# A change to a kernel

A Trainium2 kernel in Tile. Each change is traced through the code before it is run; then its result is given, and at the end why.

## The inputs

From the reference program:

~~~python
D_MODEL = 1024
BATCH = 1
SEQ = 256
DEPTH = 1
DEC_BATCH = 1
DEC_SEQ = 1024
PAST_LEN = 512
GRID_W = 64
D_BRANCH = 512
D_POOL = D_BRANCH
POOL_WINDOWS = (2, 4, 8, 16)
N_POOL_GROUPS = 4
POOL_GROUP = D_POOL // N_POOL_GROUPS
D_SGU = D_BRANCH
N_SGU_GROUPS = 4
SGU_GROUP = D_SGU // N_SGU_GROUPS
CHUNK = 128
D_MLSTM = D_BRANCH
N_MLSTM_HEADS = 4
HEAD_DIM = D_MLSTM // N_MLSTM_HEADS
MLSTM_CHUNK = 64
N_BRANCH = 3
D_FF = 4 * D_MODEL
EPS = 1e-6
IN_WIDTHS = (D_POOL, D_SGU, D_SGU, D_MLSTM, D_MLSTM, D_MLSTM, D_MLSTM, 4 * N_MLSTM_HEADS)
D_IN = D_POOL + 2 * D_SGU + 4 * D_MLSTM + 4 * N_MLSTM_HEADS + N_BRANCH * D_MODEL
kernel_name = "hybrid_pool_sgu_mlstm_diffusion_step"
_drawn_inputs = setup_inputs
def setup_inputs(seed: int = 0) -> dict:
    key = jax.random.key(seed)
    ks = jax.random.split(key, 25)
    f32 = jnp.float32
    H, Dh, D = N_MLSTM_HEADS, HEAD_DIM, D_MODEL
    def nrm(k, shape, s):
        return jax.random.normal(k, shape, f32) * s
    f_bias = 3.0 + 3.0 * jnp.linspace(0.0, 1.0, H, dtype=f32)
    b_i = nrm(ks[12], (DEPTH, 2 * H), 0.1)
    b_f = jnp.tile(f_bias, 2)[None, :] + nrm(ks[13], (DEPTH, 2 * H), 0.1)
    return {
        "x_prompt": nrm(ks[0], (BATCH, SEQ, D), 1.0),
        "x_sample": nrm(ks[1], (DEC_BATCH, DEC_SEQ, D), 1.0),
        "state_C": nrm(ks[2], (DEC_BATCH, DEPTH, 2, H, Dh, Dh), 0.1),
        "state_n": nrm(ks[3], (DEC_BATCH, DEPTH, 2, H, Dh), 0.1),
        "state_m": 1.0 + nrm(ks[4], (DEC_BATCH, DEPTH, 2, H), 0.5),
        "c": nrm(ks[5], (DEC_BATCH, D), 1.0),
        "c_ctx": nrm(ks[6], (D,), 1.0),
        "w_ada": nrm(ks[7], (DEPTH, D, 6 * D), 0.5 * D ** -0.5),
        "b_ada": nrm(ks[8], (DEPTH, 6 * D), 0.01),
        "g_norm1": 1.0 + nrm(ks[9], (DEPTH, D), 0.05),
        "g_norm2": 1.0 + nrm(ks[10], (DEPTH, D), 0.05),
        "w_in": nrm(ks[11], (DEPTH, D, D_IN), D ** -0.5),
        "b_gates": jnp.concatenate([b_i, b_f], axis=-1),
        "w_pool": nrm(ks[14], (DEPTH, N_POOL_GROUPS, POOL_GROUP, POOL_GROUP), POOL_GROUP ** -0.5),
        "pool_scale": 1.0 + nrm(ks[15], (DEPTH, D_POOL), 0.1),
        "g_sgu": 1.0 + nrm(ks[16], (DEPTH, D_SGU), 0.05),
        "w_sgu": nrm(ks[17], (DEPTH, N_SGU_GROUPS, CHUNK, CHUNK), CHUNK ** -0.5),
        "b_sgu": 1.0 + nrm(ks[18], (DEPTH, N_SGU_GROUPS, CHUNK), 0.1),
        "g_mlstm": 1.0 + nrm(ks[19], (DEPTH, D_MLSTM), 0.05),
        "w_branch": nrm(ks[20], (DEPTH, N_BRANCH, D_BRANCH, D), D_BRANCH ** -0.5),
        "w_out": nrm(ks[21], (DEPTH, D, D), D ** -0.5),
        "w_ff1": nrm(ks[22], (DEPTH, D, D_FF), D ** -0.5),
        "w_ff2": nrm(ks[23], (DEPTH, D_FF, D), D_FF ** -0.5),
        "g_final": 1.0 + nrm(ks[24], (D,), 0.05),
    }
def setup_inputs(seed=0):
    import zlib
    import numpy as np
    out = dict(_drawn_inputs(seed))
    spreads = {}
    factors = {'state_C': 5.62,
     'state_n': 8.0,
     'state_m': 8.0,
     'pool_scale': 3.369,
     'g_sgu': 5.996,
     'b_sgu': 3.218,
     'g_mlstm': 23.32,
     'g_norm2': 4.325}
    for name, (base, spread) in spreads.items():
        noise = np.random.default_rng([zlib.crc32(name.encode()), seed]).standard_normal(out[name].shape)
        drawn = base * np.exp(spread * noise) if base else spread * noise
        out[name] = __import__('jax').numpy.asarray(drawn.astype(out[name].dtype))
    for name, factor in factors.items():
        out[name] = (out[name] * factor).astype(out[name].dtype)
    return out
~~~

## The kernel

This version passes the check below. Parts that the changes do not touch are left out, as marked.

~~~python
from contextlib import ExitStack
import concourse.bass as bass
import concourse.tile as tile
from concourse import mybir
from concourse._compat import with_exitstack
F32 = mybir.dt.float32
F32R = mybir.dt.float32r
AF = mybir.ActivationFunctionType
ALU = mybir.AluOpType
PSUM = bass.MemoryType.PSUM
DRAM = bass.MemoryType.DRAM
P = 128
D = 1024
KT = D // P
NSAMP = 1024
T = 1280
NT = T // P
GROUPS = ((0, 512), (512, 512), (1024, 256))
H = 4
EPS = 1e-6
POOL_WINDOWS = (2, 4, 8, 16)
GRID_W = 64
GRID_H = NSAMP // GRID_W
PCW = NSAMP + 256
NFF = 32
NTMP, NRAW, NHL = 5, 2, 3
POOL_LO = (2, 5)
I_XP, I_SU, I_Q, I_K, I_V, I_O, I_BR = 0, 4, 8, 12, 16, 20, 24
C_COND, C_BA, C_G1, C_G2, C_PS, C_GS, C_GM, NCOLS = 0, 16, 32, 40, 48, 52, 56, 60
class Pinned:
    def __init__(self, tc, eng):
        self.tc, self.eng = tc, eng
    def __getattr__(self, op):
        def run(*args, **kw):
            return self.tc.keep_in_program_order(getattr(self.eng, op)(*args, **kw))
        return run
@with_exitstack
def hybrid_step(
    ctx: ExitStack,
    tc: tile.TileContext,
    xs, cols, consts, sel8, w_ada, b_ada, w_in, w_sv, w_gate, bg, m0, w_branch, w_out,
    w_ff1, w_ff2, w_pool, w_sgu, b_sgu, pcnt, state, gfin,
    y_out, st_out, m_out,
):
    nc = tc.nc
    engines = nc.vector, nc.scalar, nc.gpsimd, nc.tensor
    V, A, G, PE = engines
    SP = nc.sync
    cp = ctx.enter_context(tc.tile_pool(name="cp", bufs=1))
    dp = ctx.enter_context(tc.tile_pool(name="dp", bufs=1, space=DRAM))
    pa, pw = ExitStack(), ExitStack()
    sp = pa.enter_context(tc.tile_pool(name="sp", bufs=59))
    wp = pw.enter_context(tc.tile_pool(name="wp", bufs=NRAW))
    tp = pw.enter_context(tc.tile_pool(name="tp", bufs=NTMP))
    pp = pa.enter_context(tc.tile_pool(name="pp", bufs=3, space=PSUM))
    def slot(name, dt=F32R):
        return sp.tile([P, 512], dt, tag="s", name=name)
    def tmp(name, dt=F32):
        return tp.tile([P, 512], dt, tag="t", name=name)
    def ps_mm(name):
        return pp.tile([P, 512], F32, tag="mm", name=name, bufs=3)
    def ps_sd(name):
        return pp.tile([P, 512], F32, tag="sd", name=name, bufs=5)
    def small(shape, name, bufs=4):
        return cp.tile(shape, F32, tag=f"sm{shape[-1]}", name=name, bufs=bufs)
    def fetch_w(src, name):
        raw = wp.tile([P, 1024], F32, tag="raw", name=f"raw_{name}")
        SP.dma_start(raw, src)
        return raw
    def load_w(src, name, raw=None, eng=V):
        raw = fetch_w(src, name) if raw is None else raw
        hi = wp.tile([P, 1024], F32R, tag="hi", name=f"hi_{name}", bufs=NHL)
        lo = wp.tile([P, 1024], F32R, tag="lo", name=f"lo_{name}", bufs=NHL)
        A.copy(hi, raw)
        eng.tensor_tensor(lo, raw, hi.bitcast(F32), ALU.subtract)
        return hi, lo
    def split_pair(name):
        parts = []
        for g in (0, 1):
            hi, lo = slot(f"{name}h{g}"), slot(f"{name}l{g}")
            parts.append((hi, lo))
        c = slot(f"{name}c")
        parts.append((c[:, 0:256], c[:, 256:512]))
        return parts
    def split_part(name, g):
        if g < 2:
            return slot(f"{name}h{g}"), slot(f"{name}l{g}")
        c = slot(f"{name}c")
        return c[:, 0:256], c[:, 256:512]
    def put_split(part, val):
        hi, lo = part
        V.tensor_copy(hi, val)
        V.tensor_tensor(lo, val, hi.bitcast(F32), ALU.subtract)
    def dense(ps, w, acts, g, ks=range(KT)):
        n = GROUPS[g][1]
        whi, wlo = w
        for k in ks:
            ahi, alo = acts[k][g]
            s = slice(k * P, (k + 1) * P)
            PE.matmul(ps[:, :n], whi[:, s], ahi, start=k == 0, stop=False)
            PE.matmul(ps[:, :n], whi[:, s], alo, start=False, stop=False)
            PE.matmul(ps[:, :n], wlo[:, s], ahi, start=False, stop=k == KT - 1)
    def rstd_of(ssq, n, name):
        r = small([P, 16], f"rs_{name}")
        V.tensor_scalar(r[:, :n], ssq, 1.0 / n_of[name[0]], EPS, ALU.mult, ALU.add)
        G.tensor_tensor(r[:, :n], r[:, :n], neghalf[:, :n], ALU.pow)
        return r
    n_of = {"x": D, "f": D, "v": 512, "h": P}
    ccol = cp.tile([P, NCOLS], F32, name="ccol")
    shl = cp.tile([P, KT, 4], F32R, name="shl")
    z = cp.tile([P, 10 * D], F32, name="z")
    cp.tile([P, 24], F32, name="pad1")
    cst = cp.tile([P, 3 * P + 2], F32, name="cst")
# ... lines 114 to 117 left out
    neghalf = cp.tile([P, 16], F32, name="neghalf")
    V.memset(neghalf, -0.5)
    a1 = cp.tile([P, KT, 2], F32, name="a1")
    sh1 = cp.tile([P, KT, 2], F32, name="sh1")
    scr_ya = dp.tile([2, H, P, T], F32, name="scr_ya")
    scr_yb = dp.tile([2, H, P, T], F32, name="scr_yb")
    scr_yc = dp.tile([2, H, P, T], F32, name="scr_yc")
    scr_u = [[dp.tile([P, 512], F32, name=f"scr_u{g}{k}") for k in range(KT)] for g in range(2)]
    scr_mod = dp.tile([2, 4 * D], F32, name="scr_mod")
    xt = [z[:, i * D : (i + 1) * D] for i in range(NT)]
    for i in range(4):
        SP.dma_start(xt[i], xs[i])
    def norm_rows(x, n, name):
        sq = small([P, 2], f"sq_{name}")
        for hf in (0, 1):
            junk = tmp(f"junk_{name}{hf}")
            A.activation(junk, x[:, hf * 512 : hf * 512 + 512], AF.Square, accum_out=sq[:, hf : hf + 1])
        s1 = small([P, 1], f"s1_{name}")
        V.tensor_tensor(s1, sq[:, 0:1], sq[:, 1:2], ALU.add)
        return rstd_of(s1, 1, name)
    def transpose_cols(src, g, k, name):
        ps = ps_sd(f"pt_{name}{g}_{k}")
        for i in range(GROUPS[g][1] // P):
            PE.transpose(ps[:, i * P : (i + 1) * P], src[i][:, k * P : (k + 1) * P], ident)
        return ps
    def modulate_cols(dst, ps, g, k, a, sh, name):
        n, j = GROUPS[g][1], 1 if g == 2 else 0
        val = tmp(f"val_{name}{g}_{k}")
        A.activation(val[:, :n], ps[:, :n], AF.Identity, bias=sh[:, k, j : j + 1], scale=a[:, k, j : j + 1])
        if g < 2:
            A.dma_start(scr_u[g][k], val)
        part = split_part(f"{name}{k}", g)
        put_split(part, val[:, :n])
        dst[k].append(part)
    def scale_row(i):
        r = norm_rows(xt[i], 1, f"x{i}")
        V.tensor_scalar(xt[i], xt[i], r[:, 0:1], None, ALU.mult)
    ada = {}
    for b in (0, 2, 1, 3):
        if b == 1:
            raw_k0 = fetch_w(w_in[I_K], "k0")
        for k in range(KT):
            ada[b, k] = slot(f"wa{b}_{k}", F32)
            SP.dma_start(ada[b, k], w_ada[k * P : (k + 1) * P, b * 512 : (b + 1) * 512])
    raw_v0 = fetch_w(w_in[I_V], "v0")
    for i in range(4, 8):
        SP.dma_start(xt[i], xs[i])
    wg = [slot(f"wg{i}", F32)[:, 0:400].rearrange("p (k c) -> p k c", c=100) for i in range(2)]
    for i in range(2):
        SP.dma_start(wg[i], w_gate[:, 4 * i : 4 * i + 4, :])
    for i in (8, 9):
        SP.dma_start(xt[i], xs[i])
    scond = cp.tile([P, KT, 2], F32, name="scond")
    cview = ccol[:, C_COND : C_COND + 16].rearrange("p (k j) -> p k j", j=2)
    A.activation(scond, cview, AF.Sigmoid)
    V.tensor_tensor(scond, scond, cview, ALU.mult)
    sh0 = cp.tile([P, KT, 4], F32R, name="sh0")
    V.memset(sh0.bitcast(F32), 0.0)
    V.tensor_copy(shl[:, :, 0:2], scond)
    V.tensor_tensor(shl[:, :, 2:4], scond, shl[:, :, 0:2].bitcast(F32), ALU.subtract)
    V.tensor_copy(sh0[:, :, 0:2], scond)
    bav = ccol[:, C_BA : C_BA + 16].unsqueeze(2).to_broadcast([P, 16, 2])
    g1v = ccol[:, C_G1 : C_G1 + 8].unsqueeze(2).to_broadcast([P, 8, 2])
    uT = [[] for _ in range(KT)]
    mrows = [wp.tile([P, 1024], F32, tag=t, name=f"mrow_{t}", bufs=NHL) for t in ("hi", "lo")]
    pms, los = {}, []
    def mod_split(b, ks=range(KT), behind=2):
        if b not in pms:
            pms[b] = ps_sd(f"pm{b}")
        pm = pms[b]
        for k in ks:
            wh, wl = slot(f"wah{b}_{k}"), slot(f"wal{b}_{k}")
            A.copy(wh, ada[b, k])
            (G if k in POOL_LO else V).tensor_tensor(wl, ada[b, k], wh.bitcast(F32), ALU.subtract)
            PE.matmul(pm[0:4, :], shl[:, k, :], wh, start=k == 0, stop=False)
            los.append((k, wl))
            while los and (k == KT - 1 or los[0][0] <= k - behind):
                k2, w2 = los.pop(0)
                PE.matmul(pm[0:4, :], sh0[:, k2, :], w2, start=False, stop=k2 == KT - 1)
    def cols_done(b, pmv):
        half = b % 2
        kk = slice(half * 4, half * 4 + 4)
        dst = sh1 if b < 2 else a1
        V.tensor_tensor(dst[:, kk, :], pmv, bav[:, b * 4 : b * 4 + 4, :], ALU.add)
        if b >= 2:
            V.scalar_tensor_tensor(a1[:, kk, :], a1[:, kk, :], 1.0, g1v[:, kk, :], ALU.add, ALU.mult)
    def mod_cols(b):
        mrow = mrows[b // 2][0:4, 0:512]
        A.copy(mrow, pms[b][0:4, :])
        pmc = ps_mm(f"pmc{b}")
        pmv = pmc[:, 0:8].rearrange("p (c j) -> p c j", j=2)
        for c in range(4):
            PE.matmul(pmv[:, c, :], mrow[:, c * P : (c + 1) * P], cst[0:4, 3 * P : 3 * P + 2], start=True, stop=True)
        cols_done(b, pmv)
    def mod_direct(b):
        pmc = ps_mm(f"pmc{b}")
        pmv = pmc[:, 0:8].rearrange("p (c j) -> p c j", j=2)
        for k in range(KT):
            for c in range(4):
                PE.matmul(
                    pmv[:, c, :], ada[b, k][:, c * P : (c + 1) * P], scond[:, k, :],
                    start=k == 0 and c == 0, stop=k == KT - 1 and c == 3)
        cols_done(b, pmv)
    V, A, G, PE = (Pinned(tc, e) for e in engines)
    u0 = [None] * KT
    def tr(k):
        u0[k] = transpose_cols(xt[0:4], 0, k, "u")
    def mc(k):
        modulate_cols(uT, u0[k], 0, k, a1, sh1, "u")
    for i in range(4):
        scale_row(i)
    mod_direct(0)
    tr(0)
    tr(1)
    tr(2)
    mod_direct(2)
    mod_split(1, (0, 1, 2, 3))
    w_k0 = load_w(None, "k0", raw_k0)
    mc(0)
    ps_k0 = ps_mm("p_k00")
    mod_split(1, (4, 5))
    mc(1)
    tr(3)
    dense(ps_k0, w_k0, uT, 0, (0,))
    mod_split(1, (6, 7))
    mc(2)
    tr(4)
    dense(ps_k0, w_k0, uT, 0, (1,))
    mod_cols(1)
    mod_split(3, (0, 1))
    mc(3)
    tr(5)
    dense(ps_k0, w_k0, uT, 0, (2,))
    mod_split(3, (2, 3))
    tr(6)
    dense(ps_k0, w_k0, uT, 0, (3,))
    mod_split(3, (4, 5))
    w_v0 = load_w(None, "v0", raw_v0)
    mod_split(3, (6, 7))
    ps_v0 = ps_mm("p_v00")
    dense(ps_v0, w_v0, uT, 0, (0, 1, 2))
    mod_cols(3)
    dense(ps_v0, w_v0, uT, 0, (3,))
    scale_row(4)
    for k in (4, 5, 6, 7):
        mc(k)
        if k == 4:
            tr(7)
        if k > 4:
            scale_row(k)
        dense(ps_k0, w_k0, uT, 0, (k,))
        dense(ps_v0, w_v0, uT, 0, (k,))
    begun = {"k0": (w_k0, ps_k0), "v0": (w_v0, ps_v0)}
    V, A, G, PE = engines
    wgh = wp.tile([P, KT, 100], F32R, tag="hi", name="wg_hi", bufs=NHL)
    wgl = wp.tile([P, KT, 100], F32R, tag="lo", name="wg_lo", bufs=NHL)
    for i in range(2):
        ks = slice(4 * i, 4 * i + 4)
        tc.keep_in_program_order(A.copy(wgh[:, ks], wg[i]))
        tc.keep_in_program_order(V.tensor_tensor(wgl[:, ks], wg[i], wgh[:, ks].bitcast(F32), ALU.subtract))
    for g in (1, 2):
        if g == 2:
            scale_row(8)
            scale_row(9)
        t0, n = GROUPS[g]
        for k in range(KT):
            modulate_cols(uT, transpose_cols(xt[t0 // P : (t0 + n) // P], g, k, "u"), g, k, a1, sh1, "u")
    bgt = cp.tile([36, 2], F32, name="bgt")
    m0t = cp.tile([36, 1], F32, name="m0t")
    sel = cp.tile([100, 8], F32, name="sel")
    G.dma_start(bgt, bg)
    G.dma_start(m0t, m0)
    G.dma_start(sel, sel8)
    R36 = 36
    zr = [z[0:R36, i * T : (i + 1) * T] for i in range(6)]
    for g in range(3):
        t0, n = GROUPS[g]
        pg = ps_sd(f"pg{g}")
        for k in range(KT):
            ahi, alo = uT[k][g]
            PE.matmul(pg[0:100, :n], wgh[:, k, :], ahi, start=k == 0, stop=False)
            PE.matmul(pg[0:100, :n], wgh[:, k, :], alo, start=False, stop=False)
            PE.matmul(pg[0:100, :n], wgl[:, k, :], ahi, start=False, stop=k == KT - 1)
        A.activation(zr[0][:, t0 : t0 + n], pg[0:36, :n], AF.Identity, bias=bgt[:, 0:1], scale=1.0)
        V.tensor_copy(zr[1][:, t0 : t0 + n], pg[64:100, :n])
    def chunks(ap):
        return ap.rearrange("p (c t) -> p c t", t=P)
    zi, zf, z2, z3, z4, z5 = zr
    V.tensor_scalar(zf, zf, bgt[:, 1:2], None, ALU.add)
    A.activation(z2, zf, AF.Abs)
    A.activation(z2, z2, AF.Exp, scale=-1.0)
    V.tensor_scalar(z3, z2, 1.0, None, ALU.add)
    A.activation(z4, z3, AF.Ln)
    V.scalar_tensor_tensor(z5, z3, -1.0, z2, ALU.add, ALU.subtract)
    V.reciprocal(z3, z3)
    V.tensor_tensor(z5, z5, z3, ALU.mult)
    V.tensor_tensor(z4, z4, z5, ALU.subtract)
    V.scalar_tensor_tensor(zf, zf, 0.0, z4, ALU.min, ALU.subtract)
    G.memset(z4, 1.0)
    G.memset(chunks(z4)[0:32, :, 0:1], 0.0)
    G.memset(chunks(z4)[32:36, :, 127:128], 0.0)
    rev = slice(None, None, -1)
    V.tensor_tensor_scan(z2[0:32], z4[0:32], zf[0:32], 0.0, ALU.mult, ALU.add)
    V.tensor_tensor_scan(z2[32:36, rev], z4[32:36, rev], zf[32:36, rev], 0.0, ALU.mult, ALU.add)
    for lo_, hi_, smp in ((0, NSAMP, True), (NSAMP, T, False)):
        ini = m0t if smp else None
        V.tensor_tensor_scan(
            z3[0:32, lo_:hi_], zf[0:32, lo_:hi_], zi[0:32, lo_:hi_],
            ini[0:32] if smp else 0.0, ALU.add, ALU.max)
        V.tensor_tensor_scan(
            z3[32:36, lo_:hi_][:, rev], zf[32:36, lo_:hi_][:, rev], zi[32:36, lo_:hi_][:, rev],
            ini[32:36] if smp else 0.0, ALU.add, ALU.max)
    bL = cp.tile([R36, NT], F32, name="bL")
    mnew = cp.tile([R36, NT], F32, name="mnew")
    mprev = cp.tile([R36, NT], F32, name="mprev")
# ... lines 333 to 346 left out
    bm = cp.tile([R36, NT], F32, name="bm")
    V.tensor_tensor(bm, bL, mnew, ALU.subtract)
    dec = cp.tile([R36, NT], F32, name="dec")
    V.tensor_tensor(dec, bm, mprev, ALU.add)
    A.activation(dec, dec, AF.Exp)
    V.tensor_tensor(zi, zi, z2, ALU.subtract)
    V.tensor_tensor(z2, z2, z3, ALU.subtract)
    A.activation(z5, z3, AF.Exp, scale=-1.0)
    V.tensor_tensor(chunks(z4), chunks(zi), bm.unsqueeze(2).to_broadcast([R36, NT, P]), ALU.add)
    A.activation(z4, z4, AF.Exp)
    gcol = cp.tile([P, 3, NT, 8], F32, name="gcol")
# ... lines 358 to 364 left out
    GC, EM, EWS = (gcol[:, i] for i in range(3))
# ... lines 366 to 369 left out
            sel[0:36, :].unsqueeze(2).to_broadcast([R36, 8, NT]), ALU.mult)
    ones36 = tmp("ones36")[0:R36, 0:P]
    V.memset(ones36, 1.0)
    pd = ps_sd("pd")
    PE.matmul(pd[:, 0:160], ones36, dsel.rearrange("p q j c -> p (q j c)"), start=True, stop=True)
    dmb = cp.tile([P, 2, 8, NT], F32, name="dmb")
    V.tensor_copy(dmb.rearrange("p q j c -> p (q j c)"), pd[:, 0:160])
    decb, mpb = dmb[:, 0], dmb[:, 1]
    rhl = []
    for g in range(3):
        t0, n = GROUPS[g]
        r = slot(f"rhl{g}")
        V.memset(r.bitcast(F32), 0.0)
        V.tensor_copy(r[0:36, :n], z2[:, t0 : t0 + n])
        V.tensor_tensor(r[64:100, :n], z2[:, t0 : t0 + n], r[0:36, :n].bitcast(F32), ALU.subtract)
        rhl.append(r)
    selr = cp.tile([100, 8], F32R, name="selr")
    V.tensor_copy(selr, sel)
    macc = []
    def mod_piece(i, raw):
        b, k = i // 8, i % 8
        if k == 0:
            macc[:] = [tmp2(f"acc{b}_{j}") for j in range(2)]
        acc = macc
        SP.dma_start(raw, w_ada[k * P : (k + 1) * P, 2048 + b * 512 : 2048 + (b + 1) * 512])
        for j in range(2):
            if k == 0:
                V.tensor_scalar(acc[j], raw, scond[:, k, j : j + 1], None, ALU.mult)
            else:
                V.scalar_tensor_tensor(acc[j], raw, scond[:, k, j : j + 1], acc[j], ALU.mult, ALU.add)
        if k < 7:
            return
        bt = tmp2(f"bt{b}")[0:1, :]
        G.dma_start(bt, b_ada[0:1, 2048 + b * 512 : 2048 + (b + 1) * 512])
        for j in range(2):
            G.partition_all_reduce(acc[j], acc[j], P, bass.bass_isa.ReduceOp.add)
            G.tensor_tensor(acc[j][0:1, :], acc[j][0:1, :], bt, ALU.add)
            G.dma_start(scr_mod[j : j + 1, b * 512 : (b + 1) * 512], acc[j][0:1, :])
    knat = z[:, 0:1280].rearrange("p (c t) -> p c t", t=P)
    vaug = z[:, 1280:2570].rearrange("p (c t) -> p c t", t=129)
    vs = z[:, 2570:5150].rearrange("p (c d t) -> p c d t", d=2, t=129)
    S = z[:, 5150:7730].rearrange("p (c d t) -> p c d t", d=2, t=129)
    so = z[:, 7730:9010]
    hn2 = [z[:, 9010 + i * 512 : 9522 + i * 512].rearrange("p (c t) -> p c t", t=P) for i in range(2)]
    def proj(idx, name, evict, eng=V):
        w, ps = begun.pop(name, (None, None))
        w = w or load_w(w_in[idx], name, eng=eng)
        for g in range(3):
            if ps is None or g > 0:
                ps = ps_mm(f"p_{name}{g}")
                dense(ps, w, uT, g)
            evict(g, ps)
    def head_proj(h):
        tiles = {}
        kq = slot(f"kq{h}", F32)
        for nm, idx, sc in (("k", I_K, float(P) ** -0.5), ("v", I_V, 1.0), ("q", I_Q, 1.0)):
            lst = tiles[nm] = []
            def ev(g, ps):
                n = GROUPS[g][1]
                if g == 2 and nm != "v":
                    t = kq[:, 0:256] if nm == "k" else kq[:, 256:512]
                else:
                    t = slot(f"{nm}T{h}_{g}", F32)
                A.activation(t[:, :n], ps[:, :n], AF.Copy, scale=sc)
                lst.append(t)
            proj(idx + h, f"{nm}{h}", ev)
        return tiles["k"], tiles["v"], tiles["q"]
    def head(h, kT, vT, qT):
        for g in range(3):
            t0, n = GROUPS[g]
            c0, ncn = t0 // P, n // P
            ps = ps_sd(f"tk{h}_{g}")
            for c in range(ncn):
                PE.transpose(ps[:, c * P : (c + 1) * P], kT[g][:, c * P : (c + 1) * P], ident)
            A.copy(knat[:, c0 : c0 + ncn, :], chunks(ps[:, :n]))
            ps = ps_sd(f"tv{h}_{g}")
            for c in range(ncn):
                PE.transpose(ps[:, c * P : (c + 1) * P], vT[g][:, c * P : (c + 1) * P], ident)
            A.copy(vaug[:, c0 : c0 + ncn, 0:P], chunks(ps[:, :n]))
            for d in range(2):
                e = EWS[:, c0 : c0 + ncn, d * 4 + h].unsqueeze(2).to_broadcast([P, ncn, P])
                V.tensor_tensor(vs[:, c0 : c0 + ncn, d, 0:P], chunks(ps[:, :n]), e, ALU.mult)
        V.memset(vaug[:, :, P : P + 1], 1.0)
        for d in range(2):
            V.tensor_copy(vs[:, :, d, P : P + 1], EWS[:, :, d * 4 + h : d * 4 + h + 1])
        def kv(c, d):
            ps = ps_sd(f"kv{h}_{c}_{d}")
            PE.matmul(ps[:, 0:129], knat[:, c, :], vs[:, c, d, :], start=True, stop=True)
            return ps[:, 0:129]
        def dc(c, d):
            return decb[:, d * 4 + h, c : c + 1]
        SP.dma_start(S[:, 0, 0, :], state[h, :, 0, :])
        SP.dma_start(S[:, 7, 1, :], state[h, :, 1, :])
        for i in range(7):
            for d in range(2):
                c, nx = (i, i + 1) if d == 0 else (7 - i, 6 - i)
                V.scalar_tensor_tensor(S[:, nx, d, :], S[:, c, d, :], dc(c, d), kv(c, d), ALU.mult, ALU.add)
        fin = tmp(f"fin{h}")[:, 0:258].rearrange("p (d t) -> p d t", d=2)
        for d in range(2):
            c, nx = (8, 9) if d == 0 else (9, 8)
            A.copy(S[:, nx, d, :], kv(c, d))
            V.scalar_tensor_tensor(fin[:, d, :], S[:, nx, d, :], dc(nx, d), kv(nx, d), ALU.mult, ALU.add)
        A.dma_start(st_out[h], fin)
        def ev_o(g, ps):
            t0, n = GROUPS[g]
            A.activation(so[:, t0 : t0 + n], ps[:, :n], AF.Sigmoid)
        ssq = small([P, 16], f"ssq{h}")
        for g in range(3):
            t0, n = GROUPS[g]
            c0, ncn = t0 // P, n // P
            hn = hn2[(3 * h + g) % 2]
# ... lines 481 to 485 left out
            for d in range(2):
# ... lines 487 to 494 left out
                V.tensor_tensor(w[:, :n], w[:, :n], st[:, :n], ALU.mult)
                pw.append(w)
                e = tmp(f"e{h}_{g}_{d}")
                for c in range(ncn):
                    s = slice(c * P, (c + 1) * P)
                    A.activation(
                        e[:, s], rb[:, s], AF.Exp, bias=mpb[:, d * 4 + h, c0 + c : c0 + c + 1], scale=1.0)
                V.tensor_tensor(e[:, :n], e[:, :n], qT[g][:, :n], ALU.mult)
                qw.append(e)
            for cl in range(ncn):
                c = c0 + cl
# ... lines 506 to 508 left out
                for d in range(2):
                    inter = not (c == 8 and d == 0) and not (c == 9 and d == 1)
                    PE.matmul(pvv[:, d, :], pw[d][:, s], vaug[:, c, :], start=True, stop=not inter)
                    if inter:
# ... lines 513 to 517 left out
                V.reciprocal(den, den)
                A.activation(hn[:, cl, :], pvv[:, 0, 0:P], AF.Copy, scale=den[:, 0, :])
                V.scalar_tensor_tensor(hn[:, cl, :], pvv[:, 1, 0:P], den[:, 1, :], hn[:, cl, :], ALU.mult, ALU.add)
                A.activation(vs[:, c, 0, 0:P], hn[:, cl, :], AF.Square, accum_out=ssq[:, c : c + 1])
            r = rstd_of(ssq[:, c0 : c0 + ncn], ncn, f"h{h}_{g}")
            if g == 0:
                proj(I_O + h, f"o{h}", ev_o)
            ps = ps_sd(f"th{h}_{g}")
            for cl in range(ncn):
                A.activation(hn[:, cl, :], hn[:, cl, :], AF.Copy, scale=r[:, cl : cl + 1])
                PE.transpose(ps[:, cl * P : (cl + 1) * P], hn[:, cl, :], ident)
            yc = tmp(f"yc{h}_{g}")
# ... lines 530 to 542 left out
    vsq = cp.tile([P, NT, 2], F32, name="vsq")
    for q in range(2):
        wq = [load_w(w_sv[q, hf], f"sv{q}_{hf}", eng=G) for hf in range(2)]
        for i in range(NT):
            g, o = (i * P) // 512, (i * P) % 512
            if q == 0:
                vn.append(slot(f"vn{i}", F32))
            ps = ps_mm(f"sv{q}_{i}")
            for k in range(KT):
                whi, wlo = wq[k // 4]
                s = slice((k % 4) * 256, (k % 4 + 1) * 256)
                uh, ul = uT[k][g]
                PE.matmul(ps[:, :256], uh[:, o : o + P], whi[:, s], start=k == 0, stop=False)
                PE.matmul(ps[:, :256], ul[:, o : o + P], whi[:, s], start=False, stop=False)
                PE.matmul(ps[:, :256], uh[:, o : o + P], wlo[:, s], start=False, stop=k == KT - 1)
            A.copy(vn[i][:, q * 256 : (q + 1) * 256], ps[:, :256])
            A.activation(ps[:, 256:512], ps[:, :256], AF.Square, accum_out=vsq[:, i, q : q + 1])
    vs1 = small([P, 16], "vs1")[:, :NT]
    V.reduce_sum(vs1, vsq, axis=mybir.AxisListType.X)
    r = rstd_of(vs1, NT, "v")
    for i in range(NT):
        V.tensor_scalar(vn[i], vn[i], r[:, i : i + 1], None, ALU.mult)
    def zs(i, n=1):
        return z[:, i * 512 : (i + n) * 512]
# ... lines 567 to 575 left out
    def pool_project(gi):
        def ev_xp(g, ps):
            t = slot(f"xp{gi}_{g}", F32)
            n = GROUPS[g][1]
            A.copy(t[:, :n], ps[:, :n])
            xps[gi].append(t)
        proj(I_XP + gi, f"xp{gi}", ev_xp)
    def pool_window(gi):
        win, xp = POOL_WINDOWS[gi], xps[gi]
# ... lines 585 to 591 left out
        for g in range(2):
            A.copy(A1[:, g * 8 : g * 8 + 8, 8:72], xp[g].rearrange("p (r c) -> p r c", c=64))
        A.copy(E1[:, 8:264], xp[2][:, 0:256])
        def winsum(src, dst, lo_, hi_, at, eng=V):
            w, left, right = 2, 1, 0
            steps = []
            while w <= win:
                steps.append((left, right))
                left = right = w // 2
                w *= 2
            need = []
            a, b = lo_, hi_
            for l, r_ in reversed(steps):
                need.append((a, b, l, r_))
                a, b = a - l, b + r_
            for a, b, l, r_ in reversed(need):
                eng.tensor_tensor(at(dst, a, b), at(src, a - l, b - l), at(src, a + r_, b + r_), ALU.add)
                src, dst = dst, src
            return src
        ca = winsum(A1, A2, 8, 72, lambda t, a, b: t[:, :, a:b], G)
        A.copy(B1[:, 8:24, :], ca[:, :, 8:72])
        rb_ = winsum(B1, B2, 8, 24, lambda t, a, b: t[:, a:b, :])
        V.tensor_tensor(
            rb_[:, 8:24, :], rb_[:, 8:24, :],
            pinv[:, 0:NSAMP].rearrange("p (r c) -> p r c", c=GRID_W), ALU.mult)
        ce = winsum(E1, E2, 8, 264, lambda t, a, b: t[:, a:b], G)
        G.tensor_tensor(ce[:, 8:264], ce[:, 8:264], pinv[:, NSAMP:], ALU.mult)
        for g in range(3):
            n = GROUPS[g][1]
            if g < 2:
                src = rb_[:, 8 + g * 8 : 16 + g * 8, :].rearrange("p r c -> p (r c)")
            else:
                src = ce[:, 8:264]
            (G if g == 2 else V).tensor_tensor(xp[g][:, :n], src, xp[g][:, :n], ALU.subtract)
    def pool_out(gi):
        xp = xps[gi]
        for g in range(3):
            t0, n = GROUPS[g]
            ps = ps_sd(f"pp{gi}_{g}")
            PE.matmul(ps[:, :n], wpt[:, gi, :], xp[g][:, :n], start=True, stop=True)
            part = [tmp(f"ya{gi}_{g}_{i}", F32R)[:, :n] for i in range(2)]
            sc = ccol[:, C_PS + gi : C_PS + gi + 1]
            A.activation(part[0], ps[:, :n], AF.Copy, scale=sc)
            V.scalar_tensor_tensor(part[1], ps[:, :n], sc, part[0].bitcast(F32), ALU.mult, ALU.subtract)
            for i in range(2):
                A.dma_start(scr_ya[i, gi, :, t0 : t0 + n], part[i].bitcast(F32))
    SUMS = {"T1": "B11", "T3": "B12", "T2": "B22", "T4": "B21"}
    def quarter_sums(raw):
        for kk in range(4):
            b11, b21, b12, b22 = raw["B11"][kk], raw["B21"][kk], raw["B12"][kk], raw["B22"][kk]
            if raw is u_raw:
                for t, k, g in ((b11, kk, 0), (b12, kk, 1), (b22, kk + 4, 1), (b21, kk + 4, 0)):
                    SP.dma_start(t, scr_u[g][k])
            for out, x, y in ((b11, b12, b11), (b12, b22, b12), (b22, b22, b11), (b21, b22, b21)):
                V.tensor_tensor(out, x, y, ALU.subtract)
    def split_sum(dst, raw, nm):
        for kk in range(4):
            t = raw[SUMS[nm]][kk]
            if nm == "T2" and kk < 3:
                hi, lo = (six(f"t2{i}{kk}") for i in "hl")
            else:
                hi, lo = slot(f"{nm}h{kk}"), slot(f"{nm}l{kk}")
            A.copy(hi, t)
            V.tensor_tensor(lo, t, hi.bitcast(F32), ALU.subtract)
            dst[nm, kk] = hi, lo
    us = {}
    u_raw = {
        nm: [zs(i) for i in at]
        for nm, at in (("B21", (0, 1, 2, 3)), ("B22", (4, 5, 6, 7)), ("B12", (8, 9, 10, 11)), ("B11", (12, 13, 16, 17)))}
    wst = z[:, 9216:9728].rearrange("p (g c) -> p g c", c=P)
    bst = z[:, 9728:10240].rearrange("p (g c) -> p g c", c=P)
    SP.dma_start(wst, w_sgu)
    SP.dma_start(bst, b_sgu.partition_broadcast(P))
    def spatial(ci, between=None):
        mix = []
        for g in range(3):
            t0, n = GROUPS[g]
            ncn = n // P
            ps = ps_sd(f"mx{ci}_{g}")
# ... lines 671 to 675 left out
            V.scalar_tensor_tensor(
                chunks(mt[:, :n]), chunks(ps[:, :n]), ccol[:, C_GS + ci : C_GS + ci + 1],
                bst[:, ci, :].unsqueeze(1).to_broadcast([P, ncn, P]), ALU.mult, ALU.add)
            mix.append(mt)
        def ev_su(g, ps):
            t0, n = GROUPS[g]
            V.tensor_tensor(mix[g][:, :n], mix[g][:, :n], ps[:, :n], ALU.mult)
            part = split_part(f"yb{ci}", g)
            put_split(part, mix[g][:, :n])
            for i in range(2):
                A.dma_start(scr_yb[i, ci, :, t0 : t0 + n], part[i].bitcast(F32))
        if between:
            between()
        proj(I_SU + ci, f"su{ci}", ev_su)
    pool_project(3)
    pool_project(2)
# ... lines 692 to 705 left out
    def early_sums():
        split_sum(us, u_raw, "T4")
        split_sum(us, u_raw, "T3")
    spatial(3, early_sums)
    pw.close()
    edge = ctx.enter_context(tc.tile_pool(name="edge", bufs=1, side="right"))
    edge.tile([P, 120], F32, name="pad2")
    q1 = ctx.enter_context(tc.tile_pool(name="q1", bufs=1, side="right", reuse_waits="tile"))
    def first4(name, dt=F32R):
        return q1.tile([P, 512], dt, tag="e", name=name, bufs=4)
    def six(name):
        return q1.tile([P, 512], F32R, tag="th", name=name, bufs=6)
    def ring(name, dt=F32R):
        return q1.tile([P, 512], dt, tag="w", name=name, bufs=6)
    def tmp2(name, dt=F32):
        return q1.tile([P, 512], dt, tag="s", name=name, bufs=6)
    def split(raw, name, room=ring):
        hi, lo = room(f"{name}h"), room(f"{name}l")
        A.copy(hi, raw)
        V.tensor_tensor(lo, raw, hi.bitcast(F32), ALU.subtract)
        return hi, lo
    def load_half(src, name):
        raw = first4(f"raw_{name}", F32)
        SP.dma_start(raw, src)
        hi, lo = six(f"hi_{name}"), ring(f"lo_{name}")
        A.copy(hi, raw)
        V.tensor_tensor(lo, raw, hi.bitcast(F32), ALU.subtract)
        return hi, lo
    def product(ps, w, right, ks=range(4), first=True, end=True):
        whi, wlo = w
        for k in ks:
            s = slice(k % 4 * P, k % 4 * P + P)
            ahi, alo = right(k)
            PE.matmul(ps, whi[:, s], ahi, start=first and k == ks[0], stop=False)
            PE.matmul(ps, whi[:, s], alo, start=False, stop=False)
            PE.matmul(ps, wlo[:, s], ahi, start=False, stop=end and k == ks[-1])
    class Pair:
        def __init__(self, name, n, weights, raw, quad, right, context):
            self.name, self.n, self.right_, self.uc = name, n, right, context
            self.a1, self.a2, self.b1, self.b2 = (zs(i) for i in quad)
            self.rooms = {0: (first4,) * 4, 1: (ring, ring, ring, first4)}.get(n, (first4, first4, ring, ring))
            self.raw = []
            for f in range(2):
                r = zs(raw + 2 * f, 2)
                SP.dma_start(r, weights[f])
                self.raw += [r[:, 0:512], r[:, 512:1024]]
        def prod(self, w, nm):
            ps = ps_sd(f"f{nm}_{self.name}")
            product(ps, w, lambda k: self.right_[nm, k])
            return ps
        def context(self, f, w, half, first):
            o = self.pc[:, f * 256 : f * 256 + 256]
            product(o, w, lambda k: self.uc[k], range(half * 4, half * 4 + 4), first=first, end=not first)
            if not first:
                self.context_done(self.hc[:, f * 256 : f * 256 + 256], o)
        def begin(self):
            a11, a12, a21, a22 = self.raw
            self.w11 = split(a11, f"a11_{self.name}", self.rooms[0])
            ps = self.prod(self.w11, "B11")
            A.copy(self.a1, ps)
            A.copy(self.a2, ps)
            self.w12 = split(a12, f"a12_{self.name}", self.rooms[1])
            ps = self.prod(self.w12, "B21")
            V.tensor_tensor(self.a1, self.a1, ps, ALU.add)
            self.done(self.a1)
        def contexts(self):
            a11, a12, a21, a22 = self.raw
            self.pc = ps_mm(f"fc{self.name}")
            self.hc = tmp2(f"hc{self.name}")
            self.context(0, self.w11, 0, True)
            self.context(0, self.w12, 1, False)
            self.context(1, split(a21, f"a21_{self.name}", self.rooms[2]), 0, True)
            self.w22 = split(a22, f"a22_{self.name}", self.rooms[3])
            self.context(1, self.w22, 1, False)
        def rest(self):
            a11, a12, a21, a22 = self.raw
            for out, x, y, op in (
                (a22, a21, a22, ALU.add), (a21, a11, a21, ALU.subtract), (a11, a22, a11, ALU.subtract),
                (a12, a12, a11, ALU.subtract),
            ):
                V.tensor_tensor(out, x, y, op)
            ps = self.prod(self.w22, "T4")
            A.copy(self.b2, ps)
            ps = self.prod(split(a11, f"s2_{self.name}"), "T2")
            V.tensor_tensor(self.a2, self.a2, ps, ALU.add)
# ... lines 791 to 793 left out
            V.tensor_tensor(self.a2, self.a2, ps, ALU.add)
            V.tensor_tensor(self.b2, self.b1, self.b2, ALU.subtract)
            V.tensor_tensor(self.b1, self.b1, ps, ALU.add)
            self.done(self.b2)
# ... lines 798 to 802 left out
    ORDER = (1, 0, 2)
    scr_g = [[dp.tile([P, T], F32, name=f"scr_g{r}_{d}") for d in range(KT)] for r in range(3)]
    class GatePair(Pair):
        def done(self, t):
            A.activation(t, t, AF.Sigmoid)
        def context_done(self, t, ps):
            A.activation(t, ps, AF.Sigmoid)
        def store(self, r, d):
            for f, (t1, t2) in enumerate(((self.a1, self.a2), (self.b1, self.b2))):
                dst = scr_g[r][d + f]
                A.dma_start(dst[:, 0:512], t1)
                A.dma_start(dst[:, 512:1024], t2)
                A.dma_start(dst[:, 1024:1280], self.hc[:, f * 256 : f * 256 + 256])
    for kk in range(4):
        us["B11", kk], us["B21", kk], us["B22", kk] = uT[kk][0], uT[kk + 4][0], uT[kk + 4][1]
    NGP = 3 * KT // 2
    gates = {}
    def gate_pair(n):
        r, d = ORDER[n // 4], n % 4 * 2
        i = I_BR + r * KT + d
        odd = n % 2
        gates[n] = GatePair(
            f"g{n}", n, (w_in[i], w_in[i + 1]), 8 if odd else 0, (4, 5, 6, 7) if odd else (14, 15, 18, 19), us, [uT[k][2] for k in range(KT)])
    gate_pair(0)
    gates[0].begin()
# ... lines 828 to 846 left out
    def mg(d, g):
        n = GROUPS[g][1]
        return z[:, zoff[g] + d * n : zoff[g] + (d + 1) * n]
# ... lines 850 to 880 left out
    def bcast_rows(off, name):
        tl = []
        for j in range(2):
            for hf in range(2):
                t = slot(f"{name}{j}{hf}", F32)
                G.dma_start(t, scr_mod[j : j + 1, off + hf * 512 : off + (hf + 1) * 512].partition_broadcast(P))
                tl.append(t)
        return tl
    gt1 = bcast_rows(0, "gt1")
    def out_weights(g, q):
        return [load_half(w_out[q, i // 2][:, i % 2 * 512 : i % 2 * 512 + 512], f"wo{g}{q}_{i}") for i in range(4)]
# ... lines 892 to 901 left out
    a2 = cp.tile([P, KT, 2], F32, name="a2")
    sh2 = cp.tile([P, KT, 2], F32, name="sh2")
# ... lines 904 to 910 left out
    scr_x = [dp.tile([P, D], F32, name=f"scr_x{i}") for i in range(NT)]
    fsq = cp.tile([P, NT, 4], F32, name="fsq")
    def modulate_ff(g):
        t0, n = GROUPS[g]
        tiles = range(t0 // P, (t0 + n) // P)
# ... lines 916 to 951 left out
        t0, n = GROUPS[g]
# ... lines 953 to 982 left out
    NFP = NFF // 2
    scr_h = [dp.tile([P, 4, 512], F32, name=f"scr_h{fp}") for fp in range(NFP)]
    scr_c = [[dp.tile([P, 4, 512], F32, name=f"scr_c{i}{j}") for j in range(NFP // 4)] for i in range(2)]
    scr_s = [dp.tile([P, 4, 512], F32, name=f"scr_s{fp}") for fp in range(NFP)]
    scr_t = [dp.tile([P, 4, 512], F32, name=f"scr_t{fp}") for fp in range(NFP)]
    class FeedPair(Pair):
        def done(self, t):
            A.activation(t, t, AF.Relu)
            A.activation(t, t, AF.Square)
        def context_done(self, t, ps):
            A.activation(t, ps, AF.Relu)
            A.activation(t, t, AF.Square)
# ... lines 995 to 1012 left out
    def second_sums(fp):
        q = [zs(16 + i) for i in range(4)]
        for r in range(2):
            SP.dma_start(zs(16 + 2 * r, 2), w_ff2[2 * fp + r])
        b11, b12, b21, b22 = q
        for out, x, y in ((b11, b12, b11), (b12, b22, b12), (b22, b22, b11), (b21, b22, b21)):
            G.tensor_tensor(out, x, y, ALU.subtract)
        G.dma_start(scr_t[fp], zs(16, 4).rearrange("p (q c) -> p q c", c=512))
    pairs = {}
    def feed_pair(fp):
        odd = fp % 2
        pairs[fp] = FeedPair(
            f"{fp}", fp, (w_ff1[2 * fp], w_ff1[2 * fp + 1]), 4 if odd else 0, range(8, 12) if odd else range(12, 16), u2s, u2c)
# ... lines 1026 to 1029 left out
    for nm in ("T3", "T2", "T1"):
# ... lines 1031 to 1045 left out
    q2 = pb.enter_context(tc.tile_pool(name="q2", bufs=1, reuse_waits="tile"))
    p2 = pb.enter_context(tc.tile_pool(name="p2", bufs=8, space=PSUM, reuse_waits="tile"))
    gt2 = []
    for j in range(2):
        for hf in range(2):
            t = q2.tile([P, 512], F32, name=f"gt2{j}{hf}")
            G.dma_start(t, scr_mod[j : j + 1, 3 * D + hf * 512 : 3 * D + (hf + 1) * 512].partition_broadcast(P))
            gt2.append(t)
    gf = [q2.tile([P, 512], F32, name=f"gf{hf}") for hf in range(2)]
# ... lines 1055 to 1057 left out
    acc = {nm: [q2.tile([P, 512], F32, name=f"acc{nm}{j}") for j in range(5)] for nm in "UW"}
    PRODUCTS = {
# ... lines 1060 to 1062 left out
    FREE = (0, 2, 16, 18, 12, 14, 4, 6, 8, 10)
    def split2(raw, room):
        hi, lo = room("h"), room("l")
        A.copy(hi, raw)
        V.tensor_tensor(lo, raw, hi.bitcast(F32), ALU.subtract)
        return hi, lo
    def right(src, i, fp):
        if n_ == 0 and fp < len(FREE):
            raw = zs(FREE[fp])
        else:
            raw = q2.tile([P, 512], F32, tag="raw", name=f"r{i}_{fp}r", bufs=3)
        SP.dma_start(raw, src)
        def room(x):
            if n_ == 0 and fp < 3:
                return (first4 if fp < 1 else six)(f"r{i}_{fp}{x}")
            return q2.tile([P, 512], F32R, tag=f"r{x}", name=f"r{i}_{fp}{x}", bufs=NFP)
        return split2(raw, room)
    def left(src, i, fp):
        raw = zs(FREE[fp] + 1) if n_ == 0 and fp < len(FREE) else first4(f"l{i}_{fp}r", F32)
        SP.dma_start(raw, src)
        def room(x):
            if n_ == 0 and fp < 3:
                return (first4, six, ring)[fp](f"l{i}_{fp}{x}")
            return (six if x == "h" else ring)(f"l{i}_{fp}{x}")
        return split2(raw, room)
    def left_context(part, at, i, j):
        if n_ == 0 and j < 2:
            raw = q2.tile([P, 512], F32, tag="raw", name=f"c{i}_{j}r", bufs=3)
        else:
            raw = tmp2(f"c{i}_{j}r")
        SP.dma_start(raw, scr_c[part][j][:, at, :])
        return split2(raw, lambda x: q2.tile([P, 512], F32R, tag=f"c{x}", name=f"c{i}_{j}{x}", bufs=4))
    def gated_add(t, tok, hf):
        gt = gt2[(2 if tok >= 8 else 0) + hf]
        xs_ = xt[tok][:, hf * 512 : hf * 512 + 512]
        V.tensor_tensor(t, t, gt, ALU.mult)
        V.tensor_tensor(xs_, xs_, t, ALU.add)
    def first_half(tok):
        x0 = xt[tok][:, 0:512]
        A.activation(tmp2(f"junk_y{tok}0"), x0, AF.Square, accum_out=fsq[:, tok, 0:1])
        V.tensor_scalar(fsq[:, tok, 2:3], fsq[:, tok, 0:1], 1.0 / D, EPS, ALU.mult, ALU.add)
        V.tensor_tensor(x0, x0, gf[0], ALU.mult)
    def finish_rows(tok, last):
        x0, x1 = xt[tok][:, 0:512], xt[tok][:, 512:1024]
        A.activation(tmp2(f"junk_y{tok}1"), x1, AF.Square, accum_out=fsq[:, tok, 1:2])
        r = small([P, 16], f"rs_y{tok}")[:, 0:1]
        V.scalar_tensor_tensor(r, fsq[:, tok, 1:2], 1.0 / D, fsq[:, tok, 2:3], ALU.mult, ALU.add)
        G.tensor_tensor(r, r, neghalf[:, 0:1], ALU.pow)
        A.activation(x0, x0, AF.Copy, scale=r)
        out = SP if last else G
        out.dma_start(y_out[tok][:, 0:512], x0)
        V.scalar_tensor_tensor(x1, x1, r, gf[1], ALU.mult, ALU.mult)
        out.dma_start(y_out[tok][:, 512:1024], x1)
    def evict(i, j, ps):
        U, W = acc["U"][j], acc["W"][j]
        if i == 1:
            A.copy(U, ps)
        elif i == 2:
            t = tmp2(f"c11_{j}")
            V.tensor_tensor(t, U, ps, ALU.add)
            gated_add(t, R1[j], 0)
            first_half(R1[j])
        elif i == 6:
            V.tensor_tensor(U, U, ps, ALU.add)
        elif i == 7:
            V.tensor_tensor(W, U, ps, ALU.add)
        elif i == 4:
            t = tmp2(f"c21_{j}")
            V.tensor_tensor(t, W, ps, ALU.subtract)
            gated_add(t, R2[j], 0)
            first_half(R2[j])
        elif i == 5:
            V.tensor_tensor(U, U, ps, ALU.add)
            V.tensor_tensor(W, W, ps, ALU.add)
            gated_add(W, R2[j], 1)
            finish_rows(R2[j], False)
            gated_add(U, R1[j], 1)
        else:
            t = tmp2(f"c12_{j}")
            V.tensor_tensor(t, ps, gt2[(2 if R1[j] >= 8 else 0) + 1], ALU.mult)
            x1 = xt[R1[j]][:, 512:1024]
            V.tensor_tensor(x1, x1, t, ALU.add)
            finish_rows(R1[j], True)
    for n_, i in enumerate((1, 2, 6, 7, 4, 5, 3)):
        scr, at, part, cols_ = PRODUCTS[i]
        banks = [p2.tile([P, 512], F32, tag="b", name=f"w{i}_{j}", bufs=8) for j in range(5)]
        rt = []
        def times(j, fp, lhs, o):
            (h_, l_), (rh, rl) = lhs, rt[fp]
            s = slice(o, o + P)
            PE.matmul(banks[j], h_[:, s], rh, start=fp == 0, stop=False)
            PE.matmul(banks[j], l_[:, s], rh, start=False, stop=False)
            PE.matmul(banks[j], h_[:, s], rl, start=False, stop=fp == NFP - 1)
        lc = []
        def context_rows(j):
            for fp in range(4 * j, 4 * j + 4):
                times(4, fp, lc[j], fp % 4 * P)
# ... lines 1160 to 1178 left out
def _layout(inputs):
# ... lines 1180 to 1183 left out
    def col(v, n):
        return v.reshape(n, P).T
# ... lines 1186 to 1193 left out
    a["consts"] = np.concatenate(
        [
# ... lines 1196 to 1198 left out
            np.tile(np.eye(2, dtype=np.float32), (64, 1)),
# ... lines 1200 to 1232 left out
    def inv(n, win):
        t = np.arange(n)
        cnt = np.clip(t + win - win // 2, 0, n) - np.clip(t - win // 2, 0, n)
        return (np.float32(1.0) / cnt.astype(np.float32)).astype(np.float32)
# ... lines 1237 to 1242 left out
_INS = [
# ... lines 1244 to 1246 left out
_OUTS = [((NT, P, D), "y"), ((H, P, 2, 129), "st"), ((2, 4, 1), "m")]
def kernel(**inputs):
# ... lines 1249 to 1254 left out
    for name in _INS:
        arrays[f"in_{name}"] = a[name]
        args.append(nc.dram_tensor(f"in_{name}", a[name].shape, mybir.dt.from_np(a[name].dtype), kind="ExternalInput").ap())
    for shape, name in _OUTS:
        args.append(nc.dram_tensor(f"out_{name}", shape, F32, kind="ExternalOutput").ap())
# ... lines 1260 to 1269 left out
~~~

## The check

Each version is built for the chip and then run in the instruction-level simulator with its race detector on. The run must end, and the outputs must be finite and agree with the reference within bounds. A version can fail by a data race, a semaphore race, a deadlock, NaN or inf, wrong values, a read of memory that it has not written, or a refusal by the build. The simulator fills memory that was never written with NaN and refuses most reads of bytes that still belong to an earlier tile. Tile gives a tile its slot at its first write; tiles of one tag take their slots in the order in which the code first writes them, while other ready work may be reordered; a deadlock over slots is found when the kernel is built.

## Change 1, to the kernel above

~~~diff
--- before.py
+++ after.py
@@ -219,11 +219,12 @@
                     start=k == 0 and c == 0, stop=k == KT - 1 and c == 3)
         cols_done(b, pmv)
     V, A, G, PE = (Pinned(tc, e) for e in engines)
-    u0 = [None] * KT
-    def tr(k):
-        u0[k] = transpose_cols(xt[0:4], 0, k, "u")
-    def mc(k):
-        modulate_cols(uT, u0[k], 0, k, a1, sh1, "u")
+    u0 = {}
+    def tr(k, g=0):
+        t0, n = GROUPS[g]
+        u0[g, k] = transpose_cols(xt[t0 // P : (t0 + n) // P], g, k, "u")
+    def mc(k, g=0):
+        modulate_cols(uT, u0[g, k], g, k, a1, sh1, "u")
     for i in range(4):
         scale_row(i)
     mod_direct(0)
@@ -267,21 +268,43 @@
             scale_row(k)
         dense(ps_k0, w_k0, uT, 0, (k,))
         dense(ps_v0, w_v0, uT, 0, (k,))
-    begun = {"k0": (w_k0, ps_k0), "v0": (w_v0, ps_v0)}
-    V, A, G, PE = engines
+    begun = {"k0": (w_k0, []), "v0": (w_v0, [])}
+    kq0 = slot("kq0", F32)
+    def evict_kqv(nm, h, g, ps, kq):
+        n = GROUPS[g][1]
+        if g == 2 and nm != "v":
+            t = kq[:, 0:256] if nm == "k" else kq[:, 256:512]
+        else:
+            t = slot(f"{nm}T{h}_{g}", F32)
+        A.activation(t[:, :n], ps[:, :n], AF.Copy, scale=float(P) ** -0.5 if nm == "k" else 1.0)
+        return t
+    for g in (1, 2):
+        if g == 2:
+            scale_row(8)
+            scale_row(9)
+        for k in range(4):
+            tr(k, g)
+        mc(0, g)
+        mc(1, g)
+        begun["k0"][1].append(evict_kqv("k", 0, g - 1, ps_k0, kq0))
+        begun["v0"][1].append(evict_kqv("v", 0, g - 1, ps_v0, kq0))
+        ps_k0, ps_v0 = ps_mm(f"p_k0{g}"), ps_mm(f"p_v0{g}")
+        for k in range(KT):
+            if k < 4:
+                tr(k + 4, g)
+            if k < 6:
+                mc(k + 2, g)
+            dense(ps_k0, w_k0, uT, g, (k,))
+            dense(ps_v0, w_v0, uT, g, (k,))
+    begun["k0"][1].append(evict_kqv("k", 0, 2, ps_k0, kq0))
+    begun["v0"][1].append(evict_kqv("v", 0, 2, ps_v0, kq0))
     wgh = wp.tile([P, KT, 100], F32R, tag="hi", name="wg_hi", bufs=NHL)
     wgl = wp.tile([P, KT, 100], F32R, tag="lo", name="wg_lo", bufs=NHL)
     for i in range(2):
         ks = slice(4 * i, 4 * i + 4)
-        tc.keep_in_program_order(A.copy(wgh[:, ks], wg[i]))
-        tc.keep_in_program_order(V.tensor_tensor(wgl[:, ks], wg[i], wgh[:, ks].bitcast(F32), ALU.subtract))
-    for g in (1, 2):
-        if g == 2:
-            scale_row(8)
-            scale_row(9)
-        t0, n = GROUPS[g]
-        for k in range(KT):
-            modulate_cols(uT, transpose_cols(xt[t0 // P : (t0 + n) // P], g, k, "u"), g, k, a1, sh1, "u")
+        A.copy(wgh[:, ks], wg[i])
+        V.tensor_tensor(wgl[:, ks], wg[i], wgh[:, ks].bitcast(F32), ALU.subtract)
+    V, A, G, PE = engines
     bgt = cp.tile([36, 2], F32, name="bgt")
     m0t = cp.tile([36, 1], F32, name="m0t")
     sel = cp.tile([100, 8], F32, name="sel")
@@ -412,27 +435,20 @@
     so = z[:, 7730:9010]
     hn2 = [z[:, 9010 + i * 512 : 9522 + i * 512].rearrange("p (c t) -> p c t", t=P) for i in range(2)]
     def proj(idx, name, evict, eng=V):
-        w, ps = begun.pop(name, (None, None))
-        w = w or load_w(w_in[idx], name, eng=eng)
+        w = load_w(w_in[idx], name, eng=eng)
         for g in range(3):
-            if ps is None or g > 0:
-                ps = ps_mm(f"p_{name}{g}")
-                dense(ps, w, uT, g)
+            ps = ps_mm(f"p_{name}{g}")
+            dense(ps, w, uT, g)
             evict(g, ps)
     def head_proj(h):
         tiles = {}
-        kq = slot(f"kq{h}", F32)
-        for nm, idx, sc in (("k", I_K, float(P) ** -0.5), ("v", I_V, 1.0), ("q", I_Q, 1.0)):
+        kq = kq0 if h == 0 else slot(f"kq{h}", F32)
+        for nm, idx in (("k", I_K), ("v", I_V), ("q", I_Q)):
+            if f"{nm}{h}" in begun:
+                tiles[nm] = begun[f"{nm}{h}"][1]
+                continue
             lst = tiles[nm] = []
-            def ev(g, ps):
-                n = GROUPS[g][1]
-                if g == 2 and nm != "v":
-                    t = kq[:, 0:256] if nm == "k" else kq[:, 256:512]
-                else:
-                    t = slot(f"{nm}T{h}_{g}", F32)
-                A.activation(t[:, :n], ps[:, :n], AF.Copy, scale=sc)
-                lst.append(t)
-            proj(idx + h, f"{nm}{h}", ev)
+            proj(idx + h, f"{nm}{h}", lambda g, ps: lst.append(evict_kqv(nm, h, g, ps, kq)))
         return tiles["k"], tiles["v"], tiles["q"]
     def head(h, kT, vT, qT):
         for g in range(3):
~~~

### Trace

1. The hunks in order.
   - Hunk 1: `u0` becomes a dict keyed `(g, k)`; `tr` and `mc` take `g`. Tag "sd" PSUM tiles and `uT`.
   - Hunk 2a: `begun` now holds `(w, list)`; `kq0` (tag "s") and `evict_kqv` are new.
   - Hunk 2b: the loop over g = 1, 2 interleaves transposes, modulation and the k0/v0 products. Tags "sd", "mm", "s" and "t".
   - Hunk 2c: the `wgh`/`wgl` split moves behind that loop. `V, A, G, PE = engines` moves behind the split, so the loop and the split above it go through `Pinned`.
   - Hunk 3: `proj` always loads and computes; `head_proj` takes k0/v0 from `begun` and uses `kq0` for head 0.

2. Hunk 1: indices and the old calls. `tr(k)` in the unchanged part defaults to g=0: `xt[0:4]`, key `(0, k)`. `mc(k)` reads the same key.
   - g=1 gives t0=512, n=512, so `xt[4:8]`.
   - g=2 gives t0=1024, n=256, so `xt[8:10]`; `transpose_cols` runs i = 0, 1, and `modulate_cols` takes j=1 and no `scr_u` store.
   - These are the slices of the removed loop. Each key is written before it is read.

3. Are rows 4 to 9 scaled before they are transposed? `scale_row(4)` precedes the g=0 tail loop, and `if k > 4: scale_row(k)` covers 5, 6 and 7 in it. Rows 8 and 9 are scaled at the head of the g=2 trip. `xt[8]` and `xt[9]` are loaded by SP before all this in the code, by DMAs that need no slot. Tile orders each DMA before the read of its bytes, so none reads unwritten memory.

4. "sd" has five slots under a pinned order; can a transpose wait for a slot that only a later instruction frees?
   - Before the g=1 loop, pm1 and pm3 have been read by `mod_cols`, and all g=0 transposes by `mc`.
   - `tr(0..3, 1)` takes four. `mc(0)` and `mc(1)` release two, leaving 2 and 3 live.
   - k=0: `tr(4)` makes three live, `mc(2)` leaves 3 and 4.
   - k=3: `tr(7)` makes three live (5, 6, 7), `mc(5)` leaves 6 and 7.
   - k=5: `mc(7)` empties the set. k=6 and 7 only multiply.
   - g=2 repeats it. The peak is four of five, so no cycle here.

5. "mm" has three slots. Entering the loop, `ps_k0` and `ps_v0` of g=0 hold two; the third was last pmc3, read by `cols_done(3)`. The code evicts both old tiles and then creates the new ones, whose first writes are the k=0 products.
   - Code order on ScalarE: `mc(0)`, `mc(1)`, evict k, evict v, `mc(2)`.
   - On TensorE: `tr(0..3)`, `tr(4)`, k0 product, v0 product.
   - The k0 product of g=1 can take pmc3's slot, and v0's needs the k eviction. That eviction waits for the g=0 products and for earlier work, which of this trip's transposes needs only `tr(0)` and `tr(1)`, issued before. For g=2 the same holds with g=1's tiles. Nothing points backwards.

6. Is each operand of `dense(ps, w, uT, g, (k,))` there? `acts[k][g]` is a list index, so `uT[k]` must already have g+1 entries.
   - k=0: `mc(0, g)` came before the loop. k=1: `mc(1, g)` likewise. k=2: `mc(2, g)` ran in trip 0. k=7: `mc(7, g)` ran in trip 5. The lists grow in the order g = 0, 1, 2.
   - Accumulation: `start=k == 0` on the first product at k=0, `stop` on the third at k=7.
   - The two interleaved groups are in separate tiles, hence separate banks. The Trainium skill's PSUM page makes a starting matmul clear the bits of its own bank only, so neither group disturbs the other, and transposes go to "sd" banks.

7. Evictions: does each reach the right place? At g=1 the call is `evict_kqv("k", 0, 0, ...)` into `kT0_0`; at g=2 it is g-1=1 into `kT0_1`; after the loop, 2 into `kq0[:, 0:256]`. For v, all three go to their own slots. The scale is 128**-0.5 for k and 1.0 for the rest, as before. Both lists end with three entries, which `head` indexes by `kT[g]` and `vT[g]`. q of head 0 writes `kq[:, 256:512]` of the same `kq0`, a disjoint half. The operation is ScalarE reading PSUM and writing fp32 SBUF, which is legal.

8. Tag "s", 59 slots. By the loop, `ada` and its splits have had their last reads issued (`los` is drained at k=7). Live at the end of the loop: `uT` 16+16+8=40, `wg` 2, k0/v0 5 plus `kq0` 1, together 48. `wg` goes after the split, `rhl` adds 3 and q0 adds 2, giving 51. Even if two heads' sets of 8 were live together, 40+3+16=59, the same set as before, since `kq0` replaces `kq` of head 0. First writes in code order (`kT0_0`, `vT0_0`, ...) wait for nothing later.

9. `wp` tags "hi" and "lo", three slots each.
   - "hi" is first written by k0, mrow_hi (`mod_cols(1)`), v0, then wg_hi, which can take mrow_hi's slot.
   - "lo": k0, v0, mrow_lo (`mod_cols(3)`), wg_lo after mrow_lo's last read. Keeping k0 and v0 alive to the loop's end therefore blocks nothing.
   - 800 elements of `wgh` fit 1024. Readers of `wgh`/`wgl` (the `pg` loop) still come after.

10. Tag "t", five slots, now with pinned g=1 modulation: each `val` is read by `put_split` and by `A.dma_start(scr_u[g][k], val)`. The DMA is issued directly behind its activation, before any activation that could need its slot. `junk` tiles of `scale_row(8)` and `scale_row(9)` have no later reader. So a wait for a slot is always for work already issued.

11. Names and closures. `modulate_cols`, `dense` and `evict_kqv` look up `V`, `A` and `PE` at call time: pinned in the loop, plain in `head_proj`. The lambda in `head_proj` captures `nm`, `kq` and `lst`, and `proj` calls it within the same iteration, so late binding does no harm. For h=0, `"k0"` and `"v0"` hit `begun` and `"q0"` goes to `proj`; for h≥1 nothing hits. `eng` is still passed on to `load_w`. The outer `n` and `t0` are assigned again in the `pg` loop before use.

12. Moved reads of z: the gate rows `zr` overwrite z in the printed code after all transposes, and Tile orders those writes behind the reads. The head loop's call site is left out (within lines 530 to 542); the printed `head_proj` keeps its signature and its result.

13. Forecast: the version should pass. The same products are summed in the same k order. The riskiest new access is the pinned g=1 write of `ps_v0`, which needs an "mm" slot; `begun["k0"][1].append(evict_kqv("k", 0, g - 1, ps_k0, kq0))`, placed before the new tiles, closes it. What remains is a slot cycle in unprinted code.

Verdict before the run: it passes the check (chance of passing: 90 in 100).

### Result

The version passed the check.

## Why change 1 passed

A near version deadlocked:

~~~text
DeadlockException: Deadlock detected!
Tile raw_k1_1654 (needed by I-1655, InstDMACopy from kernel.py::68) is waiting for a slot of tag 'raw' of pool 'wp' (bufs=2); all of that tag's slots are held by raw_o0_1386, raw_q0_1114.
Tile p_v01_640 (needed by I-656, InstMatmult from kernel.py::35) is waiting for a slot of tag 'mm' of pool 'pp' (bufs=3); all of that tag's slots are held by p_k00_357, p_k01_639, p_v00_497.
If the tiles on a line above must be live at the same time, raise bufs= for their tag or give some of them another tag.
  line 1271, in kernel: with tile.TileContext(nc, schedule_with_timeline_sim=True) as tc:
~~~

From that version to this one:

~~~diff
--- before.py
+++ after.py
@@ -269,5 +269,14 @@
         dense(ps_k0, w_k0, uT, 0, (k,))
         dense(ps_v0, w_v0, uT, 0, (k,))
-    begun = {"k0": (w_k0, [ps_k0]), "v0": (w_v0, [ps_v0])}
+    begun = {"k0": (w_k0, []), "v0": (w_v0, [])}
+    kq0 = slot("kq0", F32)
+    def evict_kqv(nm, h, g, ps, kq):
+        n = GROUPS[g][1]
+        if g == 2 and nm != "v":
+            t = kq[:, 0:256] if nm == "k" else kq[:, 256:512]
+        else:
+            t = slot(f"{nm}T{h}_{g}", F32)
+        A.activation(t[:, :n], ps[:, :n], AF.Copy, scale=float(P) ** -0.5 if nm == "k" else 1.0)
+        return t
     for g in (1, 2):
         if g == 2:
@@ -276,13 +285,18 @@
         for k in range(4):
             tr(k, g)
-        ps1 = [ps_mm(f"p_{nm}{g}") for nm in ("k0", "v0")]
+        mc(0, g)
+        mc(1, g)
+        begun["k0"][1].append(evict_kqv("k", 0, g - 1, ps_k0, kq0))
+        begun["v0"][1].append(evict_kqv("v", 0, g - 1, ps_v0, kq0))
+        ps_k0, ps_v0 = ps_mm(f"p_k0{g}"), ps_mm(f"p_v0{g}")
         for k in range(KT):
-            mc(k, g)
             if k < 4:
                 tr(k + 4, g)
-            for (w, pss), ps in zip(begun.values(), ps1):
-                dense(ps, w, uT, g, (k,))
-                if k == 0:
-                    pss.append(ps)
+            if k < 6:
+                mc(k + 2, g)
+            dense(ps_k0, w_k0, uT, g, (k,))
+            dense(ps_v0, w_v0, uT, g, (k,))
+    begun["k0"][1].append(evict_kqv("k", 0, 2, ps_k0, kq0))
+    begun["v0"][1].append(evict_kqv("v", 0, 2, ps_v0, kq0))
     wgh = wp.tile([P, KT, 100], F32R, tag="hi", name="wg_hi", bufs=NHL)
     wgl = wp.tile([P, KT, 100], F32R, tag="lo", name="wg_lo", bufs=NHL)
@@ -422,27 +436,18 @@
     hn2 = [z[:, 9010 + i * 512 : 9522 + i * 512].rearrange("p (c t) -> p c t", t=P) for i in range(2)]
     def proj(idx, name, evict, eng=V):
-        w, started = begun.pop(name, (None, []))
-        w = w or load_w(w_in[idx], name, eng=eng)
+        w = load_w(w_in[idx], name, eng=eng)
         for g in range(3):
-            if g < len(started):
-                ps = started[g]
-            else:
-                ps = ps_mm(f"p_{name}{g}")
-                dense(ps, w, uT, g)
+            ps = ps_mm(f"p_{name}{g}")
+            dense(ps, w, uT, g)
             evict(g, ps)
     def head_proj(h):
         tiles = {}
-        kq = slot(f"kq{h}", F32)
-        for nm, idx, sc in (("k", I_K, float(P) ** -0.5), ("v", I_V, 1.0), ("q", I_Q, 1.0)):
+        kq = kq0 if h == 0 else slot(f"kq{h}", F32)
+        for nm, idx in (("k", I_K), ("v", I_V), ("q", I_Q)):
+            if f"{nm}{h}" in begun:
+                tiles[nm] = begun[f"{nm}{h}"][1]
+                continue
             lst = tiles[nm] = []
-            def ev(g, ps):
-                n = GROUPS[g][1]
-                if g == 2 and nm != "v":
-                    t = kq[:, 0:256] if nm == "k" else kq[:, 256:512]
-                else:
-                    t = slot(f"{nm}T{h}_{g}", F32)
-                A.activation(t[:, :n], ps[:, :n], AF.Copy, scale=sc)
-                lst.append(t)
-            proj(idx + h, f"{nm}{h}", ev)
+            proj(idx + h, f"{nm}{h}", lambda g, ps: lst.append(evict_kqv(nm, h, g, ps, kq)))
         return tiles["k"], tiles["v"], tiles["q"]
     def head(h, kT, vT, qT):
~~~

The change could most easily break on tag "mm" of `pp`, which has `bufs=3`. Entering the g=1 trip, `ps_k0` and `ps_v0` of g=0 fill two slots, and the trip opens two more tiles.

The near version left those two to be read in `proj`, called from `head_proj`, far behind the pinned loop. `ps1 = [ps_mm(...) for nm in ("k0", "v0")]` therefore needed four slots. The message shows it: `p_v01_640` waits while `p_k00_357`, `p_k01_639` and `p_v00_497` hold all three. The evictions could not come forward, likely because they write tag "s" slots behind `rhl`. `rhl` is itself first written behind the `uT` parts that the pinned loop still had to make. The `raw_k1_1654` line is likely downstream of this.

The passing version places `begun["k0"][1].append(evict_kqv("k", 0, g - 1, ps_k0, kq0))` and its v0 twin before the new `ps_mm` pair. Each eviction needs finished products and `mc(0, g)`, `mc(1, g)`, whose transposes are already issued. The new k0 tile can take the third slot and v0's the one that k's eviction frees. The deciding rule, that a slot is freed only once its tile's last access has finished, is shown by the code and the message.

On a chip. No chip run of this version is shown, and a pass in the simulator leaves that open.

The trace in hindsight. The forecast was right. Step 5 decided it: it counted two held "mm" tiles plus the third slot last used by pmc3, and set both evictions ahead of the new tiles' first writes, which is exactly where the near version jammed. The recount agrees elsewhere: "sd" peaks at four of five (step 4), tag "s" holds 48 at the loop's end, then 51, and 59 at the two-head bound (step 8), and `mc(7, g)` falls in trip 5 (step 6). Step 12 rested on the left-out call site of `head_proj`, and step 13 kept a doubt about a slot cycle in unprinted code; the pass settles both for this check.

To carry over. When accumulation tiles are kept open across a loop pinned to program order, count the tag's live tiles at each new first write, and check that the reader freeing the needed slot is issued earlier and does not depend on the loop's later results.
